# Delta-rule inverse tail and retention normalisation: per-head scaling moved to the scalar engine, first-block value products and key decay interleaved with the last inverse level

A Trainium2 kernel in raw Bass, reviewed for correctness before it was run.

## The reference

~~~python
import math
import jax, jax.numpy as jnp
from jax import lax
import numpy as np
D_MODEL = 2048
BATCH = 1
SEQ = 256
DEPTH = 1
DN_HEADS = 8
DN_DK = 128
DN_DV = 128
CONV_W = 4
RET_HEADS = 8
RET_DK = 64
RET_DV = 128
CHUNK = 64
ROPE_BASE = 10000.0
N_KEYS = 128
N_EXPERTS = N_KEYS * N_KEYS
PK_HEADS = 8
PK_DQ = 256
PK_TOPK = 16
TOK_BLOCK = 128
PLE_DIM = 256
EPS = 1e-6
DN_QK = DN_HEADS * DN_DK
DN_V = DN_HEADS * DN_DV
CONV_CH = 2 * DN_QK + DN_V
RET_QK = RET_HEADS * RET_DK
RET_V = RET_HEADS * RET_DV
D_MIX = DN_V + RET_V
SPLIT_SIZES = (CONV_CH, DN_V, DN_HEADS, DN_HEADS, RET_QK, RET_QK, RET_V, RET_V)
IN_COLS = CONV_CH + DN_V + 2 * DN_HEADS + 2 * RET_QK + 2 * RET_V
kernel_name = "hybrid_deltanet_retention_peer_block"
def rms_norm(x, w):
    xf = x.astype(jnp.float32)
    y = xf * lax.rsqrt(jnp.mean(xf * xf, axis=-1, keepdims=True) + EPS)
    return (y * w.astype(jnp.float32)).astype(x.dtype)
def l2norm(x):
    return x * lax.rsqrt(jnp.sum(x * x, axis=-1, keepdims=True) + EPS)
def causal_conv_silu(x, w):
    s = x.shape[1]
    xp = jnp.pad(x, ((0, 0), (CONV_W - 1, 0), (0, 0)))
    y = sum(xp[:, j:j + s, :] * w[:, j] for j in range(CONV_W))
    return jax.nn.silu(y)
def rotary(x, positions):
    half = x.shape[-1] // 2
    inv_freq = ROPE_BASE ** (-jnp.arange(half, dtype=jnp.float32) / half)
    ang = positions.astype(jnp.float32)[..., None] * inv_freq
    cos = jnp.cos(ang)[:, :, None, :]
    sin = jnp.sin(ang)[:, :, None, :]
    x1, x2 = x[..., :half], x[..., half:]
    return jnp.concatenate([x1 * cos - x2 * sin, x1 * sin + x2 * cos], axis=-1)
def _chunks(t, n):
    b, _, h = t.shape[:3]
    t = t.reshape((b, n, CHUNK, h) + t.shape[3:])
    return jnp.moveaxis(t, 3, 1)
def _unchunk(t):
    b, h, n, c = t.shape[:4]
    return jnp.moveaxis(t, 1, 3).reshape((b, n * c, h) + t.shape[4:])
def gated_delta_rule(q, k, v, g, beta):
    b, s, h, dk = q.shape
    dv = v.shape[-1]
    n = s // CHUNK
    q, k, v, g, beta = (_chunks(t, n) for t in (q, k, v, g, beta))
    g = jnp.cumsum(g, axis=-1)
    causal = jnp.tril(jnp.ones((CHUNK, CHUNK), dtype=bool))
    strict = jnp.tril(jnp.ones((CHUNK, CHUNK), dtype=bool), -1)
    decay = jnp.exp(jnp.where(causal, g[..., :, None] - g[..., None, :], -jnp.inf))
    k_beta = k * beta[..., None]
    kk = jnp.einsum('bhncd,bhnmd->bhncm', k_beta, k) * decay
    a_mat = jnp.where(strict, kk, 0.0) + jnp.eye(CHUNK, dtype=q.dtype)
    rhs = jnp.concatenate([v * beta[..., None], k_beta * jnp.exp(g)[..., None]], axis=-1)
    sol = lax.linalg.triangular_solve(a_mat, rhs, left_side=True, lower=True, unit_diagonal=True)
    u, w = sol[..., :dv], sol[..., dv:]
    attn = jnp.einsum('bhncd,bhnmd->bhncm', q, k) * decay
    def step(state, xs):
        q_c, k_c, u_c, w_c, g_c, attn_c = xs
        v_new = u_c - jnp.einsum('bhck,bhkv->bhcv', w_c, state)
        o_c = (jnp.einsum('bhck,bhkv->bhcv', q_c * jnp.exp(g_c)[..., None], state)
               + jnp.einsum('bhcm,bhmv->bhcv', attn_c, v_new))
        g_end = g_c[..., -1:]
        state = (state * jnp.exp(g_end)[..., None]
                 + jnp.einsum('bhck,bhcv->bhkv', k_c * jnp.exp(g_end - g_c)[..., None], v_new))
        return state, o_c
    state0 = jnp.zeros((b, h, dk, dv), q.dtype)
    xs = tuple(jnp.moveaxis(t, 2, 0) for t in (q, k, u, w, g, attn))
    _, out = lax.scan(step, state0, xs)
    return _unchunk(jnp.moveaxis(out, 0, 2))
def retention_chunked(q, k, v):
    b, s, h, dk = q.shape
    dv = v.shape[-1]
    n = s // CHUNK
    q, k, v = (_chunks(t, n) for t in (q, k, v))
    log_gamma = jnp.log1p(-jnp.exp2(-5.0 - jnp.arange(RET_HEADS, dtype=jnp.float32)))
    pos = jnp.arange(CHUNK, dtype=jnp.float32)
    rel = pos[:, None] - pos[None, :]
    d_mat = jnp.exp(jnp.where(rel >= 0, rel * log_gamma[:, None, None], -jnp.inf))
    attn = jnp.einsum('bhncd,bhnmd->bhncm', q, k) * d_mat[None, :, None]
    inner = jnp.einsum('bhncm,bhnmv->bhncv', attn, v)
    xi = jnp.exp((pos + 1.0) * log_gamma[:, None])[None, :, :, None]
    zeta = jnp.exp((CHUNK - 1.0 - pos) * log_gamma[:, None])[None, :, :, None]
    chunk_decay = jnp.exp(CHUNK * log_gamma)[None, :, None, None]
    def step(state, xs):
        q_c, k_c, v_c = xs
        cross = jnp.einsum('bhck,bhkv->bhcv', q_c, state) * xi
        state = state * chunk_decay + jnp.einsum('bhck,bhcv->bhkv', k_c * zeta, v_c)
        return state, cross
    state0 = jnp.zeros((b, h, dk, dv), q.dtype)
    xs = tuple(jnp.moveaxis(t, 2, 0) for t in (q, k, v))
    _, cross = lax.scan(step, state0, xs)
    return _unchunk(inner + jnp.moveaxis(cross, 0, 2))
def peer(xn, w_pq, sub_keys, expert_u, expert_v):
    b, s, d = xn.shape
    t = b * s
    xt = xn.reshape(t, d)
    q = (xt @ w_pq).reshape(t, PK_HEADS, 2, PK_DQ // 2)
    scores = jnp.einsum('thpc,hpnc->thpn', q, sub_keys).astype(jnp.float32)
    s1, i1 = lax.top_k(scores[:, :, 0], PK_TOPK)
    s2, i2 = lax.top_k(scores[:, :, 1], PK_TOPK)
    cand_s = (s1[..., :, None] + s2[..., None, :]).reshape(t, PK_HEADS, PK_TOPK * PK_TOPK)
    cand_i = (i1[..., :, None] * N_KEYS + i2[..., None, :]).reshape(t, PK_HEADS, PK_TOPK * PK_TOPK)
    top_s, sel = lax.top_k(cand_s, PK_TOPK)
    idx = jnp.take_along_axis(cand_i, sel, axis=-1)
    gates = jax.nn.softmax(top_s, axis=-1)
    nb = t // TOK_BLOCK
    idx = idx.reshape(nb, TOK_BLOCK, PK_HEADS * PK_TOPK)
    gates = gates.reshape(nb, TOK_BLOCK, PK_HEADS * PK_TOPK)
    xb = xt.reshape(nb, TOK_BLOCK, d)
    def block(args):
        x_blk, i_blk, g_blk = args
        pre = jnp.einsum('tkd,td->tk', expert_u[i_blk], x_blk).astype(jnp.float32)
        act = jax.nn.gelu(pre, approximate=False) * g_blk
        return jnp.einsum('tk,tkd->td', act.astype(x_blk.dtype), expert_v[i_blk])
    out = lax.map(block, (xb, idx, gates))
    return out.reshape(b, s, d)
def setup_inputs(seed: int = 0) -> dict:
    key = jax.random.key(seed)
    ks = jax.random.split(key, 24)
    f32 = jnp.float32
    def nrm(k, shape, scale):
        return jax.random.normal(k, shape, f32) * scale
    def gain(k, shape):
        return 1.0 + 0.02 * jax.random.normal(k, shape, f32)
    L = DEPTH
    x = nrm(ks[0], (BATCH, SEQ, D_MODEL), 1.0)
    p = nrm(ks[1], (L, BATCH, SEQ, PLE_DIM), 1.0)
    positions = (jax.random.randint(ks[2], (BATCH, 1), 0, 1024, dtype=jnp.int32)
                 + jnp.arange(SEQ, dtype=jnp.int32)[None, :])
    norm_mix = gain(ks[3], (L, D_MODEL))
    w_in = nrm(ks[4], (L, D_MODEL, IN_COLS), D_MODEL ** -0.5)
    conv_w = nrm(ks[5], (L, CONV_CH, CONV_W), CONV_W ** -0.5)
    a_log = jnp.log(jax.random.uniform(ks[6], (L, DN_HEADS), f32, 1.0, 16.0))
    dt = jnp.exp(jax.random.uniform(ks[7], (L, DN_HEADS), f32, math.log(1e-3), math.log(1e-1)))
    dt_bias = dt + jnp.log(-jnp.expm1(-dt))
    dn_norm = gain(ks[8], (L, DN_DV))
    ret_gn_w = gain(ks[9], (L, RET_V))
    ret_gn_b = nrm(ks[10], (L, RET_V), 0.02)
    w_out = nrm(ks[11], (L, D_MIX, D_MODEL), D_MIX ** -0.5)
    norm_ffn = gain(ks[12], (L, D_MODEL))
    w_pq = nrm(ks[13], (L, D_MODEL, PK_HEADS * PK_DQ), D_MODEL ** -0.5)
    sub_keys = nrm(ks[14], (L, PK_HEADS, 2, N_KEYS, PK_DQ // 2), (PK_DQ // 2) ** -0.5)
    expert_u = nrm(ks[15], (L, N_EXPERTS, D_MODEL), D_MODEL ** -0.5)
    expert_v = nrm(ks[16], (L, N_EXPERTS, D_MODEL), PK_HEADS ** -0.5)
    norm_ple = gain(ks[17], (L, D_MODEL))
    w_ple_gate = nrm(ks[18], (L, D_MODEL, D_MODEL), D_MODEL ** -0.5)
    w_ple_proj = nrm(ks[19], (L, PLE_DIM, D_MODEL), PLE_DIM ** -0.5)
    norm_final = gain(ks[20], (D_MODEL,))
    return {"x": x, "p": p, "positions": positions, "norm_mix": norm_mix, "w_in": w_in,
            "conv_w": conv_w, "a_log": a_log, "dt_bias": dt_bias, "dn_norm": dn_norm,
            "ret_gn_w": ret_gn_w, "ret_gn_b": ret_gn_b, "w_out": w_out, "norm_ffn": norm_ffn,
            "w_pq": w_pq, "sub_keys": sub_keys, "expert_u": expert_u, "expert_v": expert_v,
            "norm_ple": norm_ple, "w_ple_gate": w_ple_gate, "w_ple_proj": w_ple_proj,
            "norm_final": norm_final}
def reference(x, p, positions, norm_mix, w_in, conv_w, a_log, dt_bias, dn_norm, ret_gn_w, ret_gn_b,
              w_out, norm_ffn, w_pq, sub_keys, expert_u, expert_v, norm_ple, w_ple_gate, w_ple_proj,
              norm_final):
    f32 = jnp.float32
    b, s, _ = x.shape
    splits = [int(c) for c in np.cumsum(SPLIT_SIZES)[:-1]]
    h = x
    for i in range(DEPTH):
        hn = rms_norm(h, norm_mix[i])
        proj = jnp.einsum('bsd,dc->bsc', hn, w_in[i]).astype(f32)
        conv_in, dn_z, dn_a, dn_b, r_q, r_k, r_v, r_g = jnp.split(proj, splits, axis=-1)
        qkv = causal_conv_silu(conv_in, conv_w[i].astype(f32))
        dq, dk, dv = jnp.split(qkv, [DN_QK, 2 * DN_QK], axis=-1)
        dq = l2norm(dq.reshape(b, s, DN_HEADS, DN_DK)) * (DN_DK ** -0.5)
        dk = l2norm(dk.reshape(b, s, DN_HEADS, DN_DK))
        dv = dv.reshape(b, s, DN_HEADS, DN_DV)
        beta = jax.nn.sigmoid(dn_b)
        g = -jnp.exp(a_log[i].astype(f32)) * jax.nn.softplus(dn_a + dt_bias[i].astype(f32))
        o_dn = gated_delta_rule(dq, dk, dv, g, beta)
        o_dn = rms_norm(o_dn, dn_norm[i]) * jax.nn.silu(dn_z.reshape(b, s, DN_HEADS, DN_DV))
        o_dn = o_dn.reshape(b, s, DN_V)
        rq = rotary(r_q.reshape(b, s, RET_HEADS, RET_DK), positions)
        rk = rotary(r_k.reshape(b, s, RET_HEADS, RET_DK), positions) * (RET_DK ** -0.5)
        rv = r_v.reshape(b, s, RET_HEADS, RET_DV)
        o_r = retention_chunked(rq, rk, rv)
        mu = jnp.mean(o_r, axis=-1, keepdims=True)
        var = jnp.mean(jnp.square(o_r - mu), axis=-1, keepdims=True)
        o_r = ((o_r - mu) * lax.rsqrt(var + EPS)).reshape(b, s, RET_V)
        o_r = (o_r * ret_gn_w[i].astype(f32) + ret_gn_b[i].astype(f32)) * jax.nn.silu(r_g)
        mixed = jnp.concatenate([o_dn, o_r], axis=-1).astype(h.dtype)
        h = h + jnp.einsum('bsc,cd->bsd', mixed, w_out[i])
        hn = rms_norm(h, norm_ffn[i])
        h = h + peer(hn, w_pq[i], sub_keys[i], expert_u[i], expert_v[i])
        gate = jax.nn.sigmoid((rms_norm(h, norm_ple[i]) @ w_ple_gate[i]).astype(f32))
        ple = (p[i] @ w_ple_proj[i]).astype(f32)
        h = h + (gate * ple).astype(h.dtype)
    return rms_norm(h, norm_final)
_drawn_inputs = setup_inputs
def setup_inputs(seed=0):
    import zlib
    import numpy as np
    out = dict(_drawn_inputs(seed))
    spreads = {}
    factors = {'dn_norm': 11.183,
     'ret_gn_w': 11.174,
     'ret_gn_b': 11.436,
     'norm_ffn': 7.489,
     'norm_ple': 64.0,
     'norm_final': 8.27}
    for name, (base, spread) in spreads.items():
        noise = np.random.default_rng([zlib.crc32(name.encode()), seed]).standard_normal(out[name].shape)
        drawn = base * np.exp(spread * noise) if base else spread * noise
        out[name] = __import__('jax').numpy.asarray(drawn.astype(out[name].dtype))
    for name, factor in factors.items():
        out[name] = (out[name] * factor).astype(out[name].dtype)
    return out
~~~

## The kernel before

This version passed the check below.

Parts that the change does not touch are left out, as marked.

~~~python
from contextlib import ExitStack
import numpy as np
import concourse.bass as bass
from concourse import mybir
F32 = mybir.dt.float32
F32R = mybir.dt.float32r
BF16 = mybir.dt.bfloat16
I32 = mybir.dt.int32
U32 = mybir.dt.uint32
ALU = mybir.AluOpType
ACT = mybir.ActivationFunctionType
AX_X = mybir.AxisListType.X
ds = bass.ds
P = 128
SEQ = 256
TB = SEQ // P
D = 2048
DC = D // P
DN_HEADS, DK = 8, 128
RET_HEADS, RET_DK, RET_DV = 8, 64, 128
HALF = RET_DK // 2
CONV_CH = 3 * DN_HEADS * DK
CONV_W = 4
N_KEYS = 128
PK_HEADS = 8
TOPK = 16
PLE = 256
ALL_CONSTS = 16 * 7
EPS = 1e-6
MASKED = -1e30
LOWEST = -3.0e38
UNIT_TILES = 12
WEIGH_UNITS = 2
WEIGHINGS = TB * PK_HEADS // WEIGH_UNITS
GATE_TILES = 4
WEIGH_TILES = WEIGH_UNITS * UNIT_TILES + GATE_TILES
WEIGH_ROUNDS = WEIGH_TILES // 4
LAST_WEIGH = WEIGH_TILES * (WEIGHINGS - 1) + GATE_TILES
SPREAD = 512
G_CHUNKS = 4
G_BLOCKS = N_KEYS // G_CHUNKS
TWO_PI = 6.283185307179586
TWO_PI_PARTS = (6.28125, 0.001934051513671875, 1.2556659146142806e-06)
PI_BELOW = 3.1415925
ROUNDER = 12582912.0
HEAD_ORDER = (0, 2, 1, 3)
LEVELS = 7
SECOND_ORDER = ((0, 4, 4), (4, 8, -4), (8, G_BLOCKS, 0))
SQUARE_LEVELS = 4
U_BANK = 6
TILE = 1024
RAW = 4
SPLIT = 2
CONV_CHUNKS = CONV_CH // P
RQK_CHUNKS = 2 * RET_HEADS * RET_DK // P
IN_CHUNKS = CONV_CHUNKS + RQK_CHUNKS
ROW_GROUPS = 6
T_ROW = 2 * IN_CHUNKS
FEW = 32
MANY = SEQ - FEW
FEW_GROUPS = P // FEW
FEW_STEPS = PK_HEADS * TOPK // FEW_GROUPS
FEW_FROM = P - FEW
AHEAD = 2
FEW_SLOTS = 4
AB_ROUND = IN_CHUNKS // 2 - 2
T_OUT = T_ROW + 8 * ROW_GROUPS
T_PQ = T_OUT + 8 * D // 512
PQ_CHUNKS = PK_HEADS * 2
T_U = T_PQ + 2 * PQ_CHUNKS
CHUNKS = N_KEYS
T_V = T_U + 2 * CHUNKS
T_PLE = T_V + 2 * CHUNKS
T_GATE = T_PLE + 4
T_END = T_GATE + 8 * D // 512
TAKEN_OUT = IN_CHUNKS + ROW_GROUPS + D // 512 - 1
TAKEN_H0 = TAKEN_OUT + PQ_CHUNKS + TB
TAKEN_H = TAKEN_H0 + TB
TAKEN_PLE = TAKEN_H + 4
C_IDENT, C_IOTA, C_INVF = 0, 128, 256
C_TOKEN = 257
C_KEEP = 259
C_LEVEL = 0
C_NEGA = C_LEVEL + LEVELS * P
C_NEGD = C_NEGA + P
C_RETD = C_NEGD + P
C_MIX = C_RETD + RET_HEADS * 3 * P
# ... lines 88 to 110 left out
def build(nc, x, w_in_cols, w_in_rows, w_ab, w_out, w_pq, expert_u, expert_v, u_table, v_table, w_gate, w_ple, p_t,
          positions, norm_ffn, keep_c, mix_c, norm_cols, conv_cols, sub_keys_t, ab_cols, dn_norm, ret_gn_w,
          ret_gn_b, norm_final, out, h_spill, gate_map, few_picks, few_scales):
    with ExitStack() as ctx:
        def sb(name, shape, dt=F32):
            return ctx.enter_context(nc.sbuf_tensor(name, shape, dt))
        def sem(name):
            return ctx.enter_context(nc.semaphore(name))
# ... lines 119 to 138 left out
        ps = ctx.enter_context(nc.psum_tensor("ps", [P, 8, 512], F32))
# ... lines 140 to 192 left out
        def round_tile(act, n, slot, use, turn, first=False):
            act.wait_ge(weights_landed[slot], 16 * turn + 16)
            if not first:
                act.wait_ge(hi_used, n - SPLIT + 1)
                act.wait_ge(lo_ready, n - SPLIT + 1)
            act.activation(hi[:, use, :], raw[:, slot, :], ACT.Copy).then_inc(hi_ready, 1)
        def rest_tile(dve, n, slot, use, first=False):
            dve.wait_ge(hi_ready, n + 1)
# ... lines 201 to 224 left out
        def both_halves(bank):
            return ps[:, bank, :].rearrange("p (h t) -> p t h", h=2)
        def row_tile(pe, n, use, k, outs, last=7, turn=None, first_d=0):
            pe.wait_ge(hi_ready, n + 1)
            for tb in range(TB):
# ... lines 230 to 269 left out
        def half_range(half):
            return range(DC) if half is None else range(8 * half, 8 * half + 8)
        def turned_rows(d, half):
            bank = d // 2 if half is None else 4 + d // 2 if half == 0 else d // 2 - 4
            return ps[:, bank, (d % 2) * SEQ:(d % 2 + 1) * SEQ]
        def pe_turn_half(pe, rows_ap, half):
# ... lines 276 to 286 left out
        def turn_scale(w, d):
            return ncol[:, w, d:d + 1] if w is not None else dn_col[:] if d < DN_HEADS else 1.0
        def act_turn(act, turn, w, half=None, between={}):
            for d in half_range(half):
# ... lines 291 to 293 left out
                src = turned_rows(d, half)
                act.activation(act_hi[:, d, :], src, ACT.Copy,
                               scale=turn_scale(w, d)).then_inc(act_hi_ready, 1)
        def dve_turn(dve, turn, w, half=None, between={}):
            for d in half_range(half):
                if d in between:
                    between[d]()
                dve.wait_ge(act_hi_ready, DC * turn + 2 * (d // 2) + 2)
                src = turned_rows(d, half)
                dve.scalar_tensor_tensor(act_lo[:, d, :], src, turn_scale(w, d),
                                         act_hi[:, d, :].bitcast(F32), ALU.mult, ALU.subtract).then_inc(act_lo_ready, 1)
        def wait_turned(pe, turn, d, banks):
            pe.wait_ge(act_lo_ready, DC * turn + (max(d + 1, 8) if turn == 3 else max(d + 1, 2 * banks)))
        squares_out = region(8192, TB, D)
        taken, ab_copied, selector_ready = sem("taken"), sem("ab_copied"), sem("selector_ready")
        ab_hi_ready, ab_lo_ready, ab_used = sem("ab_hi_ready"), sem("ab_lo_ready"), sem("ab_used")
        convolved, silu_done = sem("convolved"), sem("silu_done")
        angles_ready, rows_silu = sem("angles_ready"), sem("rows_silu")
        trig_ready, q_rotated, k_rotated = sem("trig_ready"), sem("q_rotated"), sem("k_rotated")
        ret_scores, ret_masked, ret_out = sem("ret_scores"), sem("ret_masked"), sem("ret_out")
        ret_copied, ret_centered, ret_squared = sem("ret_copied"), sem("ret_centered"), sem("ret_squared")
        ret_var, ret_root, ret_gated = sem("ret_var"), sem("ret_root"), sem("ret_gated")
        qk_squared, qk_summed, qk_root, qk_normed = (sem("qk_squared"), sem("qk_summed"), sem("qk_root"),
                                                     sem("qk_normed"))
        gate_in, gate_exp, gate_ln_in, gate_ln = sem("gate_in"), sem("gate_exp"), sem("gate_ln_in"), sem("gate_ln")
        decay_row, decay_col, decay_cols_ready = sem("decay_row"), sem("decay_col"), sem("decay_cols_ready")
        decay_exp = sem("decay_exp")
        decay_spread, expo_ready, decays_ready = sem("decay_spread"), sem("expo_ready"), sem("decays_ready")
        kv_turned, k_rows, v_rows = sem("kv_turned"), sem("k_rows"), sem("v_rows")
        kk_done, att_done, att_used = sem("kk_done"), sem("att_done"), sem("att_used")
        blocks_ready = sem("blocks_ready")
        inner_done, inner_copied, outer_done, inv_updated = (sem("inner_done"), sem("inner_copied"),
                                                             sem("outer_done"), sem("inv_updated"))
        rhs_ready, new_done, new_copied = sem("rhs_ready"), sem("new_done"), sem("new_copied")
        kd_ready, state_done, state_copied = sem("kd_ready"), sem("state_done"), sem("state_copied")
        from_state, q_state, q_state_copied = sem("from_state"), sem("q_state"), sem("q_state_copied")
        o_done, o_added, o_root, o_squared = sem("o_done"), sem("o_added"), sem("o_root"), sem("o_squared")
        o_summed, o_weighted, o_scaled, values_copied = sem("o_summed"), sem("o_weighted"), sem("o_scaled"), sem("values_copied")
        x_again, last_added, h_spilled = sem("x_again"), sem("last_added"), sem("h_spilled")
        rest_summed, query_root, query_scaled = sem("rest_summed"), sem("query_root"), sem("query_scaled")
        att_first = mixed[:, 0, 1024:2048].rearrange("p (h t) -> p h t", h=RET_HEADS)
        att_second = [mixed[:, 1, 1024:2048].rearrange("p (h t) -> p h t", h=4), region(22528, 4, 2 * P)]
        sin_t, cos_t = region(3072, SEQ), region(3328, SEQ)
        angle, turns = region(3584, SEQ), region(3840, SEQ)
# ... lines 338 to 341 left out
        inv = region(2048, 4, 4, P)
        inv_t = region(18432, 4, 4, P)
        blocks = region(6144, 4, 4, P)
        expo_a = region(6144, 4, 4, P)
        expo_d = region(14336, 4, 4, P)
        att = expo_d
        inner = region(25600, 4, 4, P)
        k_row = region(4096, 4, 4, P)
        v_row = [region(27648, 2, 4, P), region(13312, 2, 4, P)]
        rhs = region(6144, 4, 4, P)
        v_new = region(20480, 4, 4, P)
        state = region(0, 2, 4, P)
        k_dec = region(1024, 2, 4, P)
        q_out = region(2048, 2, 4, P)
        o_sq = region(25600, 4, 4, P)
# ... lines 357 to 360 left out
        neg_beta_exp = gate_t[:, 112:120]
        end_dec = gate_t[:, 120:128]
        o_stat = gate_t[:, 128:176].rearrange("p (s g) -> p s g", s=3)
        ret_stat = gate_t[:, 176:176 + 64].rearrange("p (s b h) -> p s b h", s=4, b=2)
# ... lines 365 to 510 left out
        def _(act):
            act.wait_ge(ones_ready, 1)
            warm_root(act)
            for tb in range(TB):
# ... lines 515 to 517 left out
                act.activation(stat[:, 12 + tb:13 + tb], stat[:, tb:tb + 1], ACT.Sqrt, bias=eps_c,
                               scale=1.0 / D).then_inc(root_ready, 1)
            round_tile(act, *tile_at(0, 0, 4, 0), first=True)
            act.wait_ge(norms_landed, 16)
# ... lines 522 to 540 left out
            act.dma_start(dn_col[:], dn_norm.rearrange("(p o) -> p o", o=1)).then_inc(consts_landed, 16)
            act.dma_start(mixed[:, 0, 0:1024], ret_gn_w.partition_broadcast(P)).then_inc(consts_landed, 16)
            act.dma_start(mixed[:, 1, 0:1024], ret_gn_b.partition_broadcast(P)).then_inc(consts_landed, 16)
            act.dma_start(pos_i, positions.partition_broadcast(P)).then_inc(consts_landed, 16)
            with act.Fori(CONV_CHUNKS // 4, CONV_CHUNKS // 2) as i:
                chunk_round(0, i, silu)
            chunk_round(0, CONV_CHUNKS // 2, last_silu)
            act.wait_ge(consts_landed, ALL_CONSTS)
            act.activation(ab_part(0), ab_w[:, 0:8], ACT.Copy).then_inc(ab_hi_ready, 1)
            with act.Fori(CONV_CHUNKS // 2 + 1, AB_ROUND + 1) as i:
                chunk_round(0, i, lambda i, c: None)
            act.wait_ge(ab_used, 1)
            act.activation(ab_part(0), ab_w[:, 8:16], ACT.Copy).then_inc(ab_hi_ready, 1)
            with act.Fori(AB_ROUND + 1, IN_CHUNKS // 2) as i:
                chunk_round(0, i, lambda i, c: None)
# ... lines 556 to 563 left out
            act.activation(tmp8[0:8, :], tmp8[0:8, :], ACT.Exp).then_inc(gate_exp, 1)
            act.activation(tmp8[32:40, :], tmp8[32:40, :], ACT.Exp, scale=-1.0).then_inc(gate_exp, 1)
            act.activation(ab_col[:, 2:3], ab_col[:, 0:1], ACT.Exp).then_inc(gate_exp, 1)
            for k in range(4):
# ... lines 568 to 570 left out
            for k in range(4):
                round_tile(act, *tile_at(T_ROW + 12, 0, 4, k))
            with act.Fori(0, 8) as p:
                for k in range(4):
                    round_tile(act, *tile_at(T_ROW + 16, p, 4, k))
# ... lines 576 to 583 left out
            act.wait_ge(decay_cols_ready, 2)
            act.activation(end_dec, end_dec, ACT.Exp).then_inc(decay_exp, 1)
            for n, g in enumerate(HEAD_ORDER):
                act.wait_ge(expo_ready, 2 * n + 2)
# ... lines 588 to 593 left out
            act.activation(rows[:, 0:2], rows[:, 0:2], ACT.Silu).then_inc(rows_silu, 1)
            act.activation(rows[:, 4:6], rows[:, 4:6], ACT.Silu).then_inc(rows_silu, 1)
            def k_to_rows(b):
                for g in range(2):
                    act.wait_ge(kv_turned, 4 * b + 2 * g + 1)
                    act.activation(k_row[:, 2 * b + g], psg[:, 2 * g], ACT.Copy).then_inc(k_rows, 1)
            k_to_rows(0)
            for tb in range(TB):
                act.wait_ge(ret_out, tb + 1)
                act.activation(mixed[:, tb, 1024:2048], ps2[:, 2 + tb], ACT.Copy).then_inc(ret_copied, 1)
            k_to_rows(1)
            def square_ret(tb):
                act.wait_ge(ret_centered, tb + 1)
                act.activation(ret_sq[tb], mixed[:, tb, 1024:2048], ACT.Square).then_inc(ret_squared, 1)
            square_ret(0)
            def copy_inner(level):
                for g in range(4):
                    act.wait_ge(inner_done, 4 * level + g - 3)
                    act.activation(inner[:, g], psg[:, g], ACT.Copy).then_inc(inner_copied, 1)
            copy_inner(1)
            act.wait_ge(kv_turned, 8)
            square_ret(1)
            copy_inner(2)
            act.wait_ge(ret_var, 1)
            act.activation(ret_stat[:, 2], ret_stat[:, 1], ACT.Sqrt).then_inc(ret_root, 1)
            with act.Fori(3, LEVELS - 1) as level:
                copy_inner(level)
            for k in range(2):
                round_tile(act, *tile_at(T_OUT, 0, 4, k))
            copy_inner(LEVELS - 1)
            act.wait_ge(blocks_ready, 4 * LEVELS)
            for j in range(8):
                e = act.activation(k_dec[:, j // 4, j % 4], k_row[:, j // 4, j % 4], ACT.Copy, scale=end_dec[:, j:j + 1])
            e.then_inc(kd_ready, 1)
            act.wait_ge(ret_gated, TB)
            act.wait_ge(new_done, 2)
            act.activation(v_new[:, 1], psg[:, 1], ACT.Copy).then_inc(values_copied, 1)
            for g in range(2):
                act.wait_ge(state_done, g + 1)
                act.activation(state[:, g], psg[:, 4 + g], ACT.Copy).then_inc(state_copied, 1)
            def square_first(g):
                act.wait_ge(o_done, g + 1)
                act.activation(o_sq[:, g], psg[:, 6 + g], ACT.Square).then_inc(o_squared, 1)
            def copy_values(g):
                act.wait_ge(new_done, g + 3)
                act.activation(v_new[:, 2 + g], psg[:, 4 + g], ACT.Copy).then_inc(values_copied, 1)
            def scale_state(g):
                act.wait_ge(q_state, g + 1)
                for j in range(4):
                    h = 4 * g + j
                    e = act.activation(q_out[:, g, j], psg[:, 2 + g, j], ACT.Copy, scale=exp_g[:, 1, h:h + 1])
                e.then_inc(q_state_copied, 1)
            def o_roots(b):
                heads = slice(8 * b, 8 * b + 8)
                act.wait_ge(o_summed, 1 + 2 * b)
                act.activation(o_stat[:, 2, heads], o_stat[:, 0, heads], ACT.Sqrt, bias=eps_c,
                               scale=1.0 / DK).then_inc(o_root, 1)
            square_first(0)
            copy_values(0)
            square_first(1)
            copy_values(1)
            act.wait_ge(new_done, 4)
            act.dma_start(xn, x.rearrange("(b p) d -> p b d", p=P)).then_inc(x_again, 16)
            scale_state(0)
# ... lines 658 to 664 left out
            for j in range(4):
                e = act.activation(o_rows(3)[:, j], o_rows(3)[:, j], ACT.Copy, scale=o_stat[:, 1, 12 + j:13 + j])
            e.then_inc(o_scaled, 1)
            act_turn(act, 1, None)
            act.dma_start(keys_t, sub_keys_t).then_inc(keys_landed, 16)
            def group_rounds(base, after, start=2):
                for n in range(4 * 8):
                    if n >= start:
                        round_tile(act, *tile_at(base + n // 4 * 4, 0, 4, n % 4))
                    for k, step in after.items():
                        if n % 8 == k and n > 8:
                            step(n // 8 - 1)
# ... lines 677 to 684 left out
            for tb in range(TB):
# ... lines 686 to 690 left out
                act.activation(stat[:, 12 + tb:13 + tb], stat[:, 4 * tb + 3:4 * tb + 4], ACT.Sqrt,
                               bias=stat[:, 10 + tb:11 + tb], scale=1.0 / D).then_inc(query_root, 1)
            act.dma_start(h_spill.rearrange("(b p) d -> p b d", p=P), xh).then_inc(h_spilled, 16)
            act_turn(act, 2, 1)
# ... lines 695 to 698 left out
            def copy_scores(q):
                for tb in range(TB):
                    act.wait_ge(scores_done, TB * q + tb + 1)
                    act.activation(scores_quad[:, q, :, tb], ps[:, score_bank(q, tb), :].rearrange("p (j n) -> p j n", j=2),
                                   ACT.Copy).then_inc(scores_ready, 1)
            for i in range(1, PQ_CHUNKS // 2):
                for k in range(4):
# ... lines 706 to 731 left out
            FEW_ROUND = LAST_WEIGH // 4 + 2
# ... lines 733 to 757 left out
            def stage_chunk(v, r, c, first=False):
                if not first:
                    hold(act, "act", lo_used, T_V + v - 3)
                act.activation(stages[c][:, 0:MANY].unsqueeze(1), experts[:, ds(4 * r + c, 1), :],
                               ACT.Copy).then_inc(stage_hi_ready, 1)
            def value_round(half, i, here, following, first=False):
                for c in range(4):
# ... lines 765 to 796 left out
            act.wait_ge(p_landed, 16)
            act.activation(act_hi[:, 8:10, :], p_rows, ACT.Copy).then_inc(p_hi_ready, 1)
            value_round(1, G_BLOCKS - 1, G_BLOCKS - 1, None)
            warm_root(act)
# ... lines 801 to 827 left out
            for tb in (1, 0):
# ... lines 829 to 832 left out
                act.activation(gate_sig[:, 1, tb], gate_banks(1)[:, tb], ACT.Sigmoid,
                               scale=stat[:, 14 + tb:15 + tb]).then_inc(sigmoid_ready, 1)
            warm_root(act)
            act.wait_ge(first_summed, 1)
            for n, tb in enumerate((1, 0)):
                act.wait_ge(last_summed, n + 1)
                act.activation(stat[:, 12 + tb:13 + tb], stat[:, 4 * tb + 3:4 * tb + 4], ACT.Sqrt,
                               bias=stat[:, 10 + tb:11 + tb], scale=1.0 / D).then_inc(final_root, 1)
            act.wait_ge(weighted, 3)
            act.wait_ge(final_scale, 1)
            act.activation(final[:, 1, 0:1536], final[:, 1, 0:1536], ACT.Copy, scale=stat[:, 9:10]).then_inc(parts_ready[1][0], 1)
        @block.vector
        def _(dve):
# ... lines 846 to 964 left out
            dve.drain()
            dve.tensor_tensor(end_dec, g_end, gcol[:, 0, 0:8], ALU.subtract).then_inc(decay_cols_ready, 1)
            dve.wait_ge(k_rotated, 2)
            for g in HEAD_ORDER:
# ... lines 969 to 972 left out
            def mask_blocks(level, g):
                mask = level_mask[:, level:level + 1] if isinstance(level, int) else level_mask[:, ds(level, 1)]
                dve.tensor_tensor(blocks[:, g], a_mat[:, g], mask.broadcast_to([P, 4, P]), ALU.mult).then_inc(blocks_ready, 1)
            def mask_scores(h):
                dve.wait_ge(ret_scores, h + 1)
# ... lines 978 to 990 left out
            def v_to_rows(b):
                dve.drain()
                for g in range(2):
                    dve.wait_ge(kv_turned, 4 * b + 2 * g + 2)
                    beta = gcol[:, b, 32 + 4 * g:36 + 4 * g].unsqueeze(2).broadcast_to([P, 4, P])
                    dve.tensor_tensor(v_row[b][:, g], psg[:, 2 * g + 1], beta, ALU.mult).then_inc(v_rows, 1)
            eye = ident.unsqueeze(1).broadcast_to([P, 4, P])
            def first_inverse(g):
# ... lines 999 to 1001 left out
            def turn_inverse(g):
                dve.transpose(inv_t[:, g].rearrange("p j n -> p (j n)"),
                              inv[:, g].rearrange("p j n -> p (j n)")).then_inc(inv_updated, 1)
            for h in range(4):
                mask_scores(h)
# ... lines 1007 to 1017 left out
            dve.scalar_tensor_tensor(neg_beta_exp, exp_g[:, 1], -1.0, gcol[:, 1, 32:40], ALU.mult, ALU.mult)
            r4 = [mixed[:, tb, 1024:2048].rearrange("p (h d) -> p h d", h=RET_HEADS) for tb in range(TB)]
            s4 = [ret_sq[tb].rearrange("p (h d) -> p h d", h=RET_HEADS) for tb in range(TB)]
            def over_head(s, tb):
                return ret_stat[:, s, tb].unsqueeze(2).broadcast_to([P, RET_HEADS, RET_DV])
            def centre_ret(tb):
                dve.wait_ge(ret_copied, tb + 1)
                dve.tensor_reduce(ret_stat[:, 0, tb], r4[tb], AX_X, ALU.add)
                dve.drain()
                dve.tensor_scalar(ret_stat[:, 0, tb], ret_stat[:, 0, tb], 1.0 / RET_DV, None, ALU.mult)
                dve.drain()
                dve.tensor_tensor(r4[tb], r4[tb], over_head(0, tb), ALU.subtract).then_inc(ret_centered, 1)
            def sum_ret_squares(tb):
                dve.wait_ge(ret_squared, tb + 1)
                dve.tensor_reduce(ret_stat[:, 1, tb], s4[tb], AX_X, ALU.add)
            def ret_variance():
                sum_ret_squares(1)
                dve.drain()
                dve.tensor_scalar(ret_stat[:, 1], ret_stat[:, 1], 1.0 / RET_DV, EPS, ALU.mult, ALU.add).then_inc(ret_var, 1)
            centre_ret(0)
            dve.wait_ge(ret_out, 2)
            for g in range(4):
                turn_inverse(g)
            dve.wait_ge(kv_turned, 8)
            v_to_rows(1)
            for g in range(4):
                dve.wait_ge(att_done, g + 1)
                dve.tensor_tensor(att[:, g], psg[:, 4 + g], expo_d[:, g], ALU.mult).then_inc(att_used, 1)
            centre_ret(1)
            def ret_finish(tb, step):
                r = mixed[:, tb, 1024:2048]
                if step == 0:
                    if tb == 0:
                        dve.wait_ge(ret_root, 1)
                        dve.reciprocal(ret_stat[:, 3], ret_stat[:, 2])
                        dve.drain()
                    dve.tensor_tensor(r4[tb], r4[tb], over_head(3, tb), ALU.mult)
                elif step == 1:
                    dve.tensor_tensor(r, r, mixed[:, 0, 0:1024], ALU.mult)
                elif step == 2:
                    dve.tensor_tensor(r, r, mixed[:, 1, 0:1024], ALU.add)
                else:
                    dve.wait_ge(rows_silu, 2)
                    r2 = r.rearrange("p (g c) -> p g c", g=2)
                    dve.tensor_tensor(r2, r2, rows[:, 4:6, tb, :], ALU.mult).then_inc(ret_gated, 1)
                dve.drain()
            def update_inverse(level, last=False, between={}):
                for g in range(4):
                    dve.wait_ge(outer_done, 4 * level + g - 3)
                    w = 1 << level
                    if not last:
                        x = halves_of(inv[:, g], level, 0)
                        dve.tensor_tensor(x, x, change(g).rearrange("p j (b w) -> p j b w", w=w), ALU.subtract)
                    if level <= SQUARE_LEVELS:
                        dve.drain()
                        turn_inverse(g)
                    else:
                        x = halves_of(inv_t[:, g], level, 1)
                        dve.tensor_tensor(x, x, change_t(g).rearrange("p j (b w) -> p j b w", w=w),
                                          ALU.subtract).then_inc(inv_updated, 1)
                    if not last:
                        mask_blocks(level + 1, g)
                    if g in between:
                        between[g]()
            update_inverse(1, between={0: lambda: sum_ret_squares(0), 3: ret_variance})
            update_inverse(2)
            update_inverse(3)
            update_inverse(4, between={1: lambda: ret_finish(0, 0), 3: lambda: ret_finish(1, 0)})
            update_inverse(5, between={0: lambda: ret_finish(0, 1), 1: lambda: ret_finish(1, 1),
                                       2: lambda: ret_finish(0, 2), 3: lambda: ret_finish(1, 2)})
            update_inverse(LEVELS - 1, last=True, between={0: lambda: ret_finish(0, 3), 1: lambda: ret_finish(1, 3)})
            dve.wait_ge(new_done, 1)
            dve.tensor_copy(v_new[:, 0], psg[:, 0]).then_inc(new_copied, 1)
            for k in range(2):
                rest_tile(dve, *tile_at(T_OUT, 0, 4, k)[:3])
            for g in range(2):
                dve.wait_ge(from_state, g + 1)
                for j in range(4):
                    h = 4 * g + j
                    e = dve.scalar_tensor_tensor(rhs[:, 2 + g, j], psg[:, g, j], neg_beta_exp[:, h:h + 1],
                                                 v_row[1][:, g, j], ALU.mult, ALU.add)
                e.then_inc(rhs_ready, 1)
            def o_sum(g, n):
                dve.tensor_reduce(o_stat[:, 0, 4 * g:4 * g + 4 * n], o_sq[:, g:g + n].rearrange("p g j n -> p (g j) n"), AX_X,
                                  ALU.add).then_inc(o_summed, 1)
            def o_factors(b):
                heads = slice(8 * b, 8 * b + 8)
                dve.wait_ge(o_root, b + 1)
                dve.reciprocal(o_stat[:, 1, heads], o_stat[:, 2, heads])
                dve.drain()
            def z_rows(g):
# ... lines 1109 to 1114 left out
            def o_add(g):
                dve.wait_ge(q_state_copied, g + 1)
                dve.wait_ge(o_done, g + 3)
                dve.tensor_tensor(o_rows(2 + g), psg[:, g], q_out[:, g], ALU.add).then_inc(o_added, 1)
            dve.wait_ge(o_squared, 2)
            o_sum(0, 2)
# ... lines 1121 to 1124 left out
            for g in range(2):
                o_scale(g, psg[:, 6 + g])
            for g in range(2):
                dve.wait_ge(o_squared, 3 + g)
# ... lines 1129 to 1150 left out
            for tb in range(TB):
                dve.wait_ge(query_root, tb + 1)
                dve.reciprocal(stat[:, 14 + tb:15 + tb], stat[:, 12 + tb:13 + tb]).then_inc(few_scaled, 1)
                dve.drain()
                for q in range(4):
# ... lines 1156 to 1288 left out
            FEW_CHUNK = CHUNKS - 8
# ... lines 1290 to 1331 left out
            FEW_AT = {}
            FEW_U_FROM, FEW_U_TO, FEW_V_FROM, FEW_V_TO = 2, 140, 147, 253
# ... lines 1334 to 1432 left out
            def final_factor(n, tb):
                dve.wait_ge(final_root, n + 1)
                dve.reciprocal(stat[:, 8 + tb:9 + tb], stat[:, 12 + tb:13 + tb]).then_inc(final_scale, 1)
                dve.drain()
            final_factor(0, 1)
# ... lines 1438 to 1511 left out
        def _(pe):
# ... lines 1513 to 1604 left out
            for g in HEAD_ORDER:
                for j in range(4):
                    mm = pe.matmul(psg[:, g, j], channel(1, g, j), channel(1, g, j), start=True, stop=True)
                mm.then_inc(kk_done, 1)
            pe.wait_ge(q_rotated, 2)
            pe.wait_ge(k_rotated, 2)
            for h in range(RET_HEADS):
                if h == 0:
                    pe.wait_ge(expo_ready, 4)
# ... lines 1614 to 1623 left out
            def turn_kv(b):
                for g in range(2):
                    for kv in range(2):
                        for j in range(4):
                            mm = pe.transpose(psg[:, 2 * g + kv, j], channel(1 + kv, 2 * b + g, j), ident)
                        mm.then_inc(kv_turned, 1)
            pe.wait_ge(blocks_ready, 4)
            turn_kv(0)
            pe.wait_ge(ret_masked, 8)
            for tb in range(TB):
                for h in range(RET_HEADS):
                    o = ps[:, 4 + 2 * tb + h // 4, (h % 4) * P:(h % 4 + 1) * P]
                    for m in range(tb + 1):
                        weights = att_second[h // 4][:, h % 4, m * P:(m + 1) * P] if tb else att_first[:, h]
                        mm = pe.matmul(o, weights,
                                       rows[:, 2 + h // 4, m, (h % 4) * P:(h % 4 + 1) * P],
                                       start=(m == 0), stop=(m == tb))
                mm.then_inc(ret_out, 1)
            pe.wait_ge(k_rows, 2)
            pe.wait_ge(v_rows, 2)
            turn_kv(1)
            pe.wait_ge(ret_copied, 2)
            for g in range(4):
                for j in range(4):
                    mm = pe.matmul(psg[:, 4 + g, j], channel(1, g, j), channel(0, g, j), start=True, stop=True)
                mm.then_inc(att_done, 1)
            pe.wait_ge(k_rows, 4)
            pe.wait_ge(v_rows, 4)
            for level in range(1, LEVELS):
                def inner_products(g, level=level):
                    if level == 1:
                        pe.wait_ge(inv_updated, g + 1)
                    pe.wait_ge(blocks_ready, 4 * level + g + 1)
                    for j in range(4):
                        mm = pe.matmul(psg[:, g, j], blocks[:, g, j], inv_t[:, g, j], start=True, stop=True)
                    mm.then_inc(inner_done, 1)
                def outer_products(g, level=level):
                    if level == 1:
                        pe.wait_ge(att_used, 4)
                    pe.wait_ge(inner_copied, 4 * level + g - 3)
                    pe.wait_ge(inv_updated, 4 * level + g - 3)
                    for j in range(4):
                        if level < LEVELS - 1:
                            mm = pe.matmul(change(g)[:, j], inner[:, g, j], half_of(inv[:, g, j], level, 0), start=True, stop=True)
                    for j in range(4):
                        if level > SQUARE_LEVELS:
                            mm = pe.matmul(change_t(g)[:, j], inv[:, g, j], half_of(inner[:, g, j], level, 1),
                                           start=True, stop=True)
                    mm.then_inc(outer_done, 1)
                inner_products(0)
                inner_products(1)
                outer_products(0)
                inner_products(2)
                outer_products(1)
                inner_products(3)
                outer_products(2)
                outer_products(3)
            for g in range(2):
                pe.wait_ge(inv_updated, 4 * (LEVELS - 1) + g + 1)
                for j in range(4):
                    mm = pe.matmul(psg[:, g, j], inv_t[:, g, j], v_row[0][:, g, j], start=True, stop=True)
                mm.then_inc(new_done, 1)
            pe.wait_ge(kd_ready, 1)
            pe.wait_ge(inv_updated, 4 * LEVELS)
            for g in range(2):
                pe.wait_ge((new_copied, values_copied)[g], 1)
                for j in range(4):
                    mm = pe.matmul(psg[:, 4 + g, j], k_dec[:, g, j], v_new[:, g, j], start=True, stop=True)
                mm.then_inc(state_done, 1)
            def state_products(g):
                pe.wait_ge(state_copied, g + 1)
                for j in range(4):
                    mm = pe.matmul(psg[:, g, j], channel(1, 2 + g, j), state[:, g, j], start=True, stop=True)
                mm.then_inc(from_state, 1)
            def first_outputs(g):
                for j in range(4):
                    mm = pe.matmul(psg[:, 6 + g, j], att[:, g, j], v_new[:, g, j], start=True, stop=True)
                mm.then_inc(o_done, 1)
            def second_values(g):
                pe.wait_ge(rhs_ready, g + 1)
                for j in range(4):
                    mm = pe.matmul(psg[:, 4 + g, j], inv_t[:, 2 + g, j], rhs[:, 2 + g, j], start=True, stop=True)
                mm.then_inc(new_done, 1)
            def query_state(g):
                for j in range(4):
                    mm = pe.matmul(psg[:, 2 + g, j], channel(0, 2 + g, j), state[:, g, j], start=True, stop=True)
                mm.then_inc(q_state, 1)
            def second_outputs(g):
                pe.wait_ge(values_copied, g + 2)
                for j in range(4):
                    mm = pe.matmul(psg[:, g, j], att[:, 2 + g, j], v_new[:, 2 + g, j], start=True, stop=True)
                mm.then_inc(o_done, 1)
            state_products(0)
            state_products(1)
            first_outputs(0)
            second_values(0)
# ... lines 1720 to 1725 left out
            pe.wait_ge(o_scaled, 2)
            pe_turn(pe, mixed)
            row_groups(T_OUT, D // 512, IN_CHUNKS + ROW_GROUPS, turn=1)
            pe.wait_ge(last_added, TB)
# ... lines 1730 to 1807 left out
            def ple_tile(g):
                n, _, use, _ = tile_at(T_PLE, 0, 4, g)
                pe.wait_ge(taken, TAKEN_H0 if g < 2 else TAKEN_H + g - 1)
                row_tile(pe, n, use, 0, [ps[:, 2 - 2 * (g % 2) + tb, :] for tb in range(TB)], last=0, first_d=8)
            for half in range(2):
# ... lines 1813 to 1827 left out
_OUTS = [((1, SEQ, D), "float32")]
def kernel(**inputs):
# ... lines 1830 to 1880 left out
    args = [nc.dram_tensor(k, v.shape, _mybir.dt.from_np(v.dtype), kind="ExternalInput").ap()
            for k, v in arrays.items()]
    args.append(nc.dram_tensor("out_0", (SEQ, D), F32, kind="ExternalOutput").ap())
    args.append(nc.dram_tensor("h_spill", (SEQ, D), F32, kind="Internal").ap())
    args.append(nc.dram_tensor("gate_map", (P * CHUNKS * MANY, 1), F32, kind="Internal").ap())
    args.append(nc.dram_tensor("few_picks", (FEW, 3, PK_HEADS, TOPK), U32, kind="Internal").ap())
    args.append(nc.dram_tensor("few_scales", (FEW, 1), F32, kind="Internal").ap())
# ... lines 1888 to 1891 left out
~~~

## The change

The change shortens the serial stretch around the last level of the blockwise triangular inverse. The per-head retention scaling leaves the vector engine and becomes ScalarE copies with a per-partition scale, placed between the `inner` copies of levels 3 and 4. The first block's value products are issued as soon as their own group of `inv_t` is final, and the decayed keys are produced per group beside the last `inner` copies. The wait for the whole inverse before the state products is replaced by narrower waits per group, so the state recurrence can start earlier.

~~~diff
--- before.py
+++ after.py
@@ -312,8 +312,9 @@
         trig_ready, q_rotated, k_rotated = sem("trig_ready"), sem("q_rotated"), sem("k_rotated")
         ret_scores, ret_masked, ret_out = sem("ret_scores"), sem("ret_masked"), sem("ret_out")
         ret_copied, ret_centered, ret_squared = sem("ret_copied"), sem("ret_centered"), sem("ret_squared")
         ret_var, ret_root, ret_gated = sem("ret_var"), sem("ret_root"), sem("ret_gated")
+        ret_scale_ready, ret_scaled = sem("ret_scale_ready"), sem("ret_scaled")
         qk_squared, qk_summed, qk_root, qk_normed = (sem("qk_squared"), sem("qk_summed"), sem("qk_root"),
                                                      sem("qk_normed"))
         gate_in, gate_exp, gate_ln_in, gate_ln = sem("gate_in"), sem("gate_exp"), sem("gate_ln_in"), sem("gate_ln")
         decay_row, decay_col, decay_cols_ready = sem("decay_row"), sem("decay_col"), sem("decay_cols_ready")
@@ -605,27 +606,40 @@
             def square_ret(tb):
                 act.wait_ge(ret_centered, tb + 1)
                 act.activation(ret_sq[tb], mixed[:, tb, 1024:2048], ACT.Square).then_inc(ret_squared, 1)
             square_ret(0)
-            def copy_inner(level):
+            def copy_inner(level, between=None):
                 for g in range(4):
                     act.wait_ge(inner_done, 4 * level + g - 3)
                     act.activation(inner[:, g], psg[:, g], ACT.Copy).then_inc(inner_copied, 1)
+                    if between is not None:
+                        between(g)
             copy_inner(1)
             act.wait_ge(kv_turned, 8)
             square_ret(1)
             copy_inner(2)
             act.wait_ge(ret_var, 1)
             act.activation(ret_stat[:, 2], ret_stat[:, 1], ACT.Sqrt).then_inc(ret_root, 1)
-            with act.Fori(3, LEVELS - 1) as level:
-                copy_inner(level)
+            r4 = [mixed[:, tb, 1024:2048].rearrange("p (h d) -> p h d", h=RET_HEADS) for tb in range(TB)]
+            def scale_ret(tb, first):
+                if tb == 0 and first == 0:
+                    act.wait_ge(ret_scale_ready, 1)
+                for h in (first, first + 1):
+                    e = act.activation(r4[tb][:, h], r4[tb][:, h], ACT.Copy, scale=ret_stat[:, 3, tb, h:h + 1])
+                if first == RET_HEADS - 2:
+                    e.then_inc(ret_scaled, 1)
+            copy_inner(3, between=lambda g: scale_ret(0, 2 * g))
+            copy_inner(4, between=lambda g: scale_ret(1, 2 * g))
+            copy_inner(5)
             for k in range(2):
                 round_tile(act, *tile_at(T_OUT, 0, 4, k))
-            copy_inner(LEVELS - 1)
-            act.wait_ge(blocks_ready, 4 * LEVELS)
-            for j in range(8):
-                e = act.activation(k_dec[:, j // 4, j % 4], k_row[:, j // 4, j % 4], ACT.Copy, scale=end_dec[:, j:j + 1])
-            e.then_inc(kd_ready, 1)
+            def decay_keys(g):
+                if g == 0:
+                    act.wait_ge(blocks_ready, 4 * LEVELS)
+                for j in range(4):
+                    e = act.activation(k_dec[:, g, j], k_row[:, g, j], ACT.Copy, scale=end_dec[:, 4 * g + j:4 * g + j + 1])
+                e.then_inc(kd_ready, 1)
+            copy_inner(LEVELS - 1, between=lambda g: decay_keys(g - 2) if g >= 2 else None)
             act.wait_ge(ret_gated, TB)
             act.wait_ge(new_done, 2)
             act.activation(v_new[:, 1], psg[:, 1], ACT.Copy).then_inc(values_copied, 1)
             for g in range(2):
@@ -1045,23 +1059,21 @@
                 dve.tensor_tensor(att[:, g], psg[:, 4 + g], expo_d[:, g], ALU.mult).then_inc(att_used, 1)
             centre_ret(1)
             def ret_finish(tb, step):
                 r = mixed[:, tb, 1024:2048]
-                if step == 0:
-                    if tb == 0:
-                        dve.wait_ge(ret_root, 1)
-                        dve.reciprocal(ret_stat[:, 3], ret_stat[:, 2])
-                        dve.drain()
-                    dve.tensor_tensor(r4[tb], r4[tb], over_head(3, tb), ALU.mult)
-                elif step == 1:
+                if step == 1:
+                    dve.wait_ge(ret_scaled, tb + 1)
                     dve.tensor_tensor(r, r, mixed[:, 0, 0:1024], ALU.mult)
                 elif step == 2:
                     dve.tensor_tensor(r, r, mixed[:, 1, 0:1024], ALU.add)
                 else:
                     dve.wait_ge(rows_silu, 2)
                     r2 = r.rearrange("p (g c) -> p g c", g=2)
                     dve.tensor_tensor(r2, r2, rows[:, 4:6, tb, :], ALU.mult).then_inc(ret_gated, 1)
                 dve.drain()
+            def ret_scale():
+                dve.wait_ge(ret_root, 1)
+                dve.reciprocal(ret_stat[:, 3], ret_stat[:, 2]).then_inc(ret_scale_ready, 1)
             def update_inverse(level, last=False, between={}):
                 for g in range(4):
                     dve.wait_ge(outer_done, 4 * level + g - 3)
                     w = 1 << level
@@ -1079,16 +1091,17 @@
                         mask_blocks(level + 1, g)
                     if g in between:
                         between[g]()
             update_inverse(1, between={0: lambda: sum_ret_squares(0), 3: ret_variance})
-            update_inverse(2)
+            update_inverse(2, between={2: ret_scale})
             update_inverse(3)
-            update_inverse(4, between={1: lambda: ret_finish(0, 0), 3: lambda: ret_finish(1, 0)})
-            update_inverse(5, between={0: lambda: ret_finish(0, 1), 1: lambda: ret_finish(1, 1),
-                                       2: lambda: ret_finish(0, 2), 3: lambda: ret_finish(1, 2)})
-            update_inverse(LEVELS - 1, last=True, between={0: lambda: ret_finish(0, 3), 1: lambda: ret_finish(1, 3)})
-            dve.wait_ge(new_done, 1)
-            dve.tensor_copy(v_new[:, 0], psg[:, 0]).then_inc(new_copied, 1)
+            update_inverse(4, between={1: lambda: ret_finish(0, 1), 3: lambda: ret_finish(1, 1)})
+            update_inverse(5, between={0: lambda: ret_finish(0, 2), 1: lambda: ret_finish(1, 2),
+                                       2: lambda: ret_finish(0, 3), 3: lambda: ret_finish(1, 3)})
+            def first_new_values():
+                dve.wait_ge(new_done, 1)
+                dve.tensor_copy(v_new[:, 0], psg[:, 0]).then_inc(new_copied, 1)
+            update_inverse(LEVELS - 1, last=True, between={1: first_new_values})
             for k in range(2):
                 rest_tile(dve, *tile_at(T_OUT, 0, 4, k)[:3])
             for g in range(2):
                 dve.wait_ge(from_state, g + 1)
@@ -1648,8 +1661,13 @@
                     mm = pe.matmul(psg[:, 4 + g, j], channel(1, g, j), channel(0, g, j), start=True, stop=True)
                 mm.then_inc(att_done, 1)
             pe.wait_ge(k_rows, 4)
             pe.wait_ge(v_rows, 4)
+            def first_values(g):
+                pe.wait_ge(inv_updated, 4 * (LEVELS - 1) + g + 1)
+                for j in range(4):
+                    mm = pe.matmul(psg[:, g, j], inv_t[:, g, j], v_row[0][:, g, j], start=True, stop=True)
+                mm.then_inc(new_done, 1)
             for level in range(1, LEVELS):
                 def inner_products(g, level=level):
                     if level == 1:
                         pe.wait_ge(inv_updated, g + 1)
@@ -1674,19 +1692,17 @@
                 inner_products(1)
                 outer_products(0)
                 inner_products(2)
                 outer_products(1)
+                if level == LEVELS - 1:
+                    first_values(0)
                 inner_products(3)
                 outer_products(2)
+                if level == LEVELS - 1:
+                    first_values(1)
                 outer_products(3)
             for g in range(2):
-                pe.wait_ge(inv_updated, 4 * (LEVELS - 1) + g + 1)
-                for j in range(4):
-                    mm = pe.matmul(psg[:, g, j], inv_t[:, g, j], v_row[0][:, g, j], start=True, stop=True)
-                mm.then_inc(new_done, 1)
-            pe.wait_ge(kd_ready, 1)
-            pe.wait_ge(inv_updated, 4 * LEVELS)
-            for g in range(2):
+                pe.wait_ge(kd_ready, g + 1)
                 pe.wait_ge((new_copied, values_copied)[g], 1)
                 for j in range(4):
                     mm = pe.matmul(psg[:, 4 + g, j], k_dec[:, g, j], v_new[:, g, j], start=True, stop=True)
                 mm.then_inc(state_done, 1)
@@ -1700,8 +1716,9 @@
                     mm = pe.matmul(psg[:, 6 + g, j], att[:, g, j], v_new[:, g, j], start=True, stop=True)
                 mm.then_inc(o_done, 1)
             def second_values(g):
                 pe.wait_ge(rhs_ready, g + 1)
+                pe.wait_ge(inv_updated, 4 * (LEVELS - 1) + 3 + g)
                 for j in range(4):
                     mm = pe.matmul(psg[:, 4 + g, j], inv_t[:, 2 + g, j], rhs[:, 2 + g, j], start=True, stop=True)
                 mm.then_inc(new_done, 1)
             def query_state(g):
~~~

## The check

The check is the build for the chip, then a run in the instruction-level simulator with its race detector on. The run must end, and the outputs must be finite and agree with the reference within bounds. The ways it can end:

A. it passes
B. a data race: two accesses to the same memory (SBUF, PSUM or DRAM) that nothing orders, a PSUM bank conflict among them
C. a semaphore race: a wait that different increments can meet, or an increment or clear that is not ordered with a wait and can change what the wait sees
D. deadlock or hang: instructions wait on each other for ever, whether the build finds the cycle, the simulator stops, or the run times out
E. NaN or inf turns up in an output or on the way
F. wrong values: finite, but they differ from the reference by more than the check allows
G. a read of memory that was never written or still holds another tile's data, or an access out of bounds
H. the build refuses the kernel: no space, an operand or instruction that the hardware rules do not allow, or a check of the builder such as low-precision accumulation
I. the chip stops the program with an error

## The review, before the run

**Retention scaling.** `ret_scale` runs in `update_inverse(2)` after g=2 and waits for `ret_root`. ACT raises it after `copy_inner(2)` and `ret_var`. The last copy needs `inner_done` 8, and PE issues `inner_products(3)` before `outer_products(2)`, so there is no cycle.
- `scale_ret(0, 0)` waits for `ret_scale_ready`. `ret_scaled` rises once per `tb`, at h=7, and DVE waits `tb + 1` before step 1.
- The in-place writes to `mixed[:, tb, 1024:2048]` follow `ret_centered` and ACT's own square. Steps 1, 2 and 3 stay ordered on DVE with drains. Safe.

**Unrolled `copy_inner(3..5)`.** The thresholds `4 * level + g - 3` are unchanged, with `inner_done` 9 to 20. Safe.

**`decay_keys`.** It waits for `blocks_ready` 28 (7 levels of 4). The last increment comes in `update_inverse(5)`, g=3, which needs nothing ACT does later. `kd_ready` rises twice, against waits `g + 1`. Every `mask_blocks` read of `a_mat` has finished before `k_dec` is written. Safe.

**`first_values`.** Group 0 waits for `inv_updated` 25 and group 1 for 26, which are the level-6 updates of those groups. Banks 0 and 1 were emptied by ACT (`inner_copied` 21 and 22, waited on by the outer products).
- DVE's `first_new_values`, after g=1, needs `new_done` 1. PE can give that once update g=0 has run. No deadlock.
- The state products reuse banks 4 and 5. PE already holds `inv_updated` 26, so DVE has finished with those banks.

**`second_values`.** It needs `inv_t[:, 2 + g]`. The threshold 27+g is right, and `rhs_ready` implies it anyway through DVE order.

**Least trusted: bank 6 in `first_outputs(0)`.** The old code ordered PE after all of level 6 in two ways: `pe.wait_ge(inv_updated, 4 * LEVELS)`, and `new_copied`, which DVE raised only after the entire last `update_inverse`. Both are gone. `new_copied` now rises between g=1 and g=2, and the full wait became waits inside `second_values`.

The order on PE is `state_products(0)`, `state_products(1)`, `first_outputs(0)`, `second_values(0)`. So `first_outputs(0)` writes `psg[:, 6]` before the new wait for 27.

The definition of `change_t` is not shown. The outer products wait for `att_used` 4 before their first write, and `att_done` filled `psg[:, 4 + g]`. The changes therefore very probably occupy bank 4+g, as two 64-column halves, which puts `change_t(2)` in bank 6. DVE reads it in `update_inverse(6)` at g=2, in `dve.tensor_tensor(x, x, change_t(g)...)`.

These are the waits PE passes after issuing `outer_products(2)` and before `first_outputs(0)`:
- `inv_updated` 26, then `inner_copied` 24 and `inv_updated` 24 in `outer_products(3)`;
- `kd_ready` 1 and 2, from ACT, backed by `blocks_ready` 28 from DVE's level 5;
- `new_copied` 1, from DVE before g=2;
- `values_copied` 1 and `state_copied` 1 and 2, from ACT, backed by `ret_gated` 2 (now level 5) and by PE's own `new_done` and `state_done`.

None of them follows DVE's g=2 update. The read of bank 6 and the matmul write to bank 6 are unordered. In time DVE will probably be far ahead, so values would come out right, but a detector that works from ordering reports it. The Trainium skill's PSUM page also requires guarding by bank and quadrant, since the hardware does not arbitrate.

Bank 7 is probably fine: `first_outputs(1)` appears to follow `second_values(0)`, whose `rhs_ready` wait puts it after all of `update_inverse(6)`.

The remaining escape is `change_t(g)` living in bank g instead. Then the narrower waits could suffice.

**Other.** Two more semaphores are unlikely to exhaust the pool. A `Copy` with a `[P, 1]` scale is already used elsewhere. Moving the multiply to ACT barely alters numerics.

Chances: A 20%, B 71%, C 2%, D 3%, E 0.5%, F 1.5%, G 1%, H 1%, I 0%.

Forecast: B

## The result

The version failed with a data race.

~~~text
PsumBankConflict: PSUM bank conflict (core 0): PE WRITE(ps) and the earlier DVE READ(ps) both use PSUM bank 6, partitions 0-31, and nothing orders them: the earlier instruction is DVE instruction #470 and engine PE is only synchronized with DVE instructions through #469. Two engines may not access one 2048-byte PSUM bank within the same 32-partition quadrant at the same time, reads included and whether or not their bytes overlap (here partitions 0-127 on DVE and 0-127 on PE): the bank is one single-ported RAM per partition and the hardware does not arbitrate. On trn2 the NEFF runs to completion and NRT reports TRAINIUM_NC_ERROR_TYPE_PSUM_COLLISION (NRT_EXEC_COMPLETED_WITH_ERR, code 1004), a colliding read can return corrupted data and a colliding Activation or DVE write is mostly dropped; measured for every pairing of a PE write, an Activation read or write and a DVE read or write in one block, clean across quadrants and across banks. Order the two with a semaphore wait, or put them on different banks. (neuron-cc's scheduler fences such pairs, in a pass concourse does not run; Tile serializes the accesses to each PSUM bank.)
Prior Instruction I-4176 : DVE TensorTensor wait:S[outer_done]>=23 out=[dt.float32@arena_set+19520:[[32768, 128], [128, 4], [1, 64]]] in=[dt.float32@arena_set+19520:[[32768, 128], [128, 4], [1, 64]], dt.float32@ps_set+3136:[[4096, 128], [128, 4], [1, 64]]] op=AluOpType.subtract  update:S[inv_updated]++1
Current Instruction I-11140 :  PE Matmult out=[dt.float32@ps_set+3072:[[4096, 128], [1, 128]]] in=[dt.float32@arena_set+20480:[[32768, 128], [1, 128]], dt.float32@arena_set+14336:[[32768, 128], [1, 128]]] start_tensor_calc=True stop_tensor_calc=True tile_size=(128, 128) tile_position=(0, 0) 
~~~

## The repair

A later version passed the same check. Against the failing version:

~~~diff
--- before.py
+++ after.py
@@ -1706,24 +1706,24 @@
                 for j in range(4):
                     mm = pe.matmul(psg[:, 4 + g, j], k_dec[:, g, j], v_new[:, g, j], start=True, stop=True)
                 mm.then_inc(state_done, 1)
             def state_products(g):
                 pe.wait_ge(state_copied, g + 1)
                 for j in range(4):
                     mm = pe.matmul(psg[:, g, j], channel(1, 2 + g, j), state[:, g, j], start=True, stop=True)
                 mm.then_inc(from_state, 1)
             def first_outputs(g):
+                pe.wait_ge(inv_updated, 4 * (LEVELS - 1) + 3 + g)
                 for j in range(4):
                     mm = pe.matmul(psg[:, 6 + g, j], att[:, g, j], v_new[:, g, j], start=True, stop=True)
                 mm.then_inc(o_done, 1)
             def second_values(g):
                 pe.wait_ge(rhs_ready, g + 1)
-                pe.wait_ge(inv_updated, 4 * (LEVELS - 1) + 3 + g)
                 for j in range(4):
                     mm = pe.matmul(psg[:, 4 + g, j], inv_t[:, 2 + g, j], rhs[:, 2 + g, j], start=True, stop=True)
                 mm.then_inc(new_done, 1)
             def query_state(g):
                 for j in range(4):
                     mm = pe.matmul(psg[:, 2 + g, j], channel(0, 2 + g, j), state[:, g, j], start=True, stop=True)
                 mm.then_inc(q_state, 1)
             def second_outputs(g):
                 pe.wait_ge(values_copied, g + 2)
~~~

## Which parts matter

Each of these was run through the same check:

- only the part of the repair at lines 1715 to 1715 (from `for j in range(4):`) of the failing version: passed the check
- only the part of the repair at lines 1720 to 1720 (from `pe.wait_ge(inv_updated, 4 * (LEVELS - 1) + 3 + g)`) of the failing version: failed with a data race, as before

## Why

The two instructions in the message can be placed from printed numbers.

- **DVE read.** It carries `wait:S[outer_done]>=23`. `update_inverse` waits for `4 * level + g - 3`, so at level 6 the value 23 means g=2. Its second input starts at `ps_set+3136`. Bank 6 starts at 6 × 512 = 3072, so this is `change_t(2)`: columns 64 to 127 of each head in bank 6.
- **PE write.** It goes to `ps_set+3072`, and its operands start at arena offsets 20480 and 14336, the regions of `v_new` and `att`. This is j=0 of `first_outputs(0)`, which writes `psg[:, 6 + g, j]`. Its columns 3072 to 3199 cover the read's 3136 to 3199, so the two share bytes as well as a bank.

Before the change, two things kept them apart:
- PE waited `pe.wait_ge(inv_updated, 4 * LEVELS)`, that is 28, before the state products.
- DVE raised `new_copied` only after the whole last `update_inverse`, and PE waited for that too.

The change removed both. `first_new_values` now runs on DVE after g=1, so `new_copied` rises before the g=2 update. The full wait became `pe.wait_ge(inv_updated, 4 * (LEVELS - 1) + 3 + g)` inside `second_values`.

PE issues `state_products(0)`, `state_products(1)`, `first_outputs(0)`, `second_values(0)`. The first wait to reach 27 therefore stood after the write to bank 6.

What PE held at that write was `inv_updated` 26 from `first_values(1)`, `kd_ready` 2, `new_copied` 1, and ACT's `values_copied` and `state_copied`. None of these follows the g=2 update. The message says PE is synchronized with DVE through #469 while the read is #470. That fits #469 being the `tensor_copy` that raises `new_copied`, the last DVE work before g=2.

The repair puts the wait at the head of `first_outputs`. `inv_updated` stands at 24 after level 5 and rises once per group at level 6. For g=0 the value 27 is therefore reached exactly by the DVE instruction that reads bank 6. For g=1 the value 28 covers group 3, which by the same layout reads bank 7. The increment is attached to the reading instruction, so this is a real ordering and not a silenced check. It adds no cycle: the g=2 and g=3 updates wait for `outer_done` 23 and 24, which PE raised in `outer_products(2)` and `outer_products(3)`, and the DVE work before them is finished once `new_copied` is raised.

The runs of parts decide between the two edits. The added wait alone passed. Deleting the wait in `second_values` alone failed as before. The deletion is only tidying: `rhs_ready` is raised by DVE after all of level 6, and in the repaired version PE has already waited for 27.

The retention scaling on ACT, the split `kd_ready`, the early `first_values` and the two new semaphores remain in the version that passes. They are not at fault in themselves. The early `first_new_values` matters only because it weakened what `new_copied` implied.

Not settled: whether the values would have differed, since no comparison with the reference is shown. The call of `first_outputs(1)` is left out, but the printed order puts it after `second_values(0)`, whose `rhs_ready` wait follows all of level 6, so the group 3 read of bank 7 was ordered before it in the failing version too. Restoring the old wait of 28 before the state products should also order the pair (not run).

## On a chip

It could do harm: the Trainium skill's PSUM page says the hardware does not arbitrate such a pair, that overlapping accesses end in status 1004, and that a colliding read mostly returns wrong data; here the bytes also overlap, so an early PE write would corrupt `inv_t[:, 2]`. From the code, the g=2 update can follow directly on `new_copied`, while PE still has the first block's state products, ACT's copies and eight more matmuls to get through. An actual collision therefore looks unlikely, and nothing shown measures the timing.

## The review in hindsight

The forecast was right in letter, bank, instruction and mechanism. The deciding step was to list every wait PE passes "after issuing `outer_products(2)` and before `first_outputs(0)`" and ask, for each, which DVE instruction it follows. The entry "`new_copied` 1, from DVE before g=2" is the same boundary the message draws between #469 and #470.

The review also noticed that the old order came from two sources and that the change removed both, so it did not accept the replacement wait in `second_values` as equivalent.

The definition of `change_t` was left out. The review inferred bank 4+g and 64-column halves from the `att_used` wait, and address 3136 confirms that for group 2. It left open that the changes might live in bank g, which was fair on the lines available. The claim that `rhs_ready` already covers `second_values` agrees with the repaired version, which passes without that wait, though `first_outputs(0)` there waits for 27 first, so the pass does not test the claim alone. No real flaw.

## What to carry to other kernels

When one broad wait is replaced by narrower ones, list everything the broad wait protected, including the freeing of PSUM banks, and check that each first write to a reused bank comes, in program order, after a wait that covers the other engines' earlier accesses to that bank. A wait placed at the consumer of the data does not protect a write to a reused bank that the same engine issues earlier. When a producer's signal is moved earlier, recheck every later access that relied on it only because of where it used to stand in its engine's order. Guard PSUM by bank and quadrant, as the skill's PSUM page says, even where timing makes an overlap look improbable.
